# A change to a kernel

A Trainium2 kernel in raw Bass. Each change is traced through the code before it is run; then its result is given, and at the end why.

## The inputs

From the reference program:

~~~python
D_MODEL = 1024
BATCH = 1
SEQ = 256
DEPTH = 2
MEM_LEN = 256
HEAD_DIM = 64
ROPE_THETA = 10000.0
NORM_EPS = 1e-6
BLOCK = 128
SWA_HEADS = 8
SWA_KV_HEADS = 2
SWA_WINDOW = 128
MLA_HEADS = 8
MLA_Q_RANK = 384
MLA_KV_RANK = 256
MLA_NOPE_DIM = 64
MLA_ROPE_DIM = 32
MLA_V_DIM = 64
A_Q = SWA_HEADS * HEAD_DIM
A_KV = SWA_KV_HEADS * HEAD_DIM
EVEN_IN = A_Q + 2 * A_KV + MLA_Q_RANK + MLA_KV_RANK + MLA_ROPE_DIM
EVEN_SPLITS = [A_Q, A_Q + A_KV, A_Q + 2 * A_KV, A_Q + 2 * A_KV + MLA_Q_RANK,
               A_Q + 2 * A_KV + MLA_Q_RANK + MLA_KV_RANK]
EVEN_OUT = SWA_HEADS * HEAD_DIM + MLA_HEADS * MLA_V_DIM
DIL_HEADS = D_MODEL // HEAD_DIM
DIL_PATTERNS = ((128, 1), (512, 4), (2048, 16))
X_HEADS = 4
X_HEAD_DIM = 128
FFN_HIDDEN = -(-8 * D_MODEL // (3 * 256)) * 256
GRID_W = 64
CTX_LEN = 256
EPS = 1e-6
POOL_WINDOWS = (2, 4, 8, 16)
POOL_GROUPS = 4
POOL_GROUP_DIM = D_MODEL // 16
POOL_WIDTH = POOL_GROUPS * POOL_GROUP_DIM
SGU_CHUNK = 128
SGU_HEADS = 4
NA_KH = 8
def setup_inputs(seed=0):
    out = dict(first_inputs(seed))
    for name, value in second_inputs(seed + 1).items():
        if name != "x":
            out[name + "_2"] = value
    return out
def setup_inputs(seed=0):
    import zlib
    import numpy as np
    out = dict(_drawn_inputs(seed))
    spreads = {}
    factors = {'l0_mix_norm': 8.0,
     'l0_sinks': 7.463,
     'l0_q_norm': 8.0,
     'l0_kv_norm': 8.0,
     'l0_x_norm': 8.0,
     'l0_mem_norm': 8.0,
     'l0_ffn_norm': 6.231,
     'l1_mix_norm': 8.0,
     'l1_x_norm': 8.0,
     'l1_mem_norm': 8.0,
     'l1_ffn_norm': 6.571,
     'ctx_2': 21.48,
     'pool_scale_2': 2.708,
     'na_rpb_2': 7.528,
     'c_ctx_2': 8.0}
    for name, (base, spread) in spreads.items():
        noise = np.random.default_rng([zlib.crc32(name.encode()), seed]).standard_normal(out[name].shape)
        drawn = base * np.exp(spread * noise) if base else spread * noise
        out[name] = jnp.asarray(drawn.astype(out[name].dtype))
    for name, factor in factors.items():
        out[name] = (out[name] * factor).astype(out[name].dtype)
    return out
~~~

## The kernel

This version passes the check below. Parts that the changes do not touch are left out, as marked.

~~~python
from contextlib import ExitStack
import numpy as np
import concourse.bass as bass
from concourse import mybir
F32 = mybir.dt.float32
F32R = mybir.dt.float32r
I32 = mybir.dt.int32
ACT = mybir.ActivationFunctionType
ALU = mybir.AluOpType
AX = mybir.AxisListType
P = 128
D = 1024
KD = D // P
S = 256
# ... lines 15 to 20 left out
BANK = 512
SLOT = 2048
NRAW = 2
# ... lines 24 to 40 left out
        for name, rows in vecs:
# ... lines 42 to 107 left out
def build(nc, A, out):
    vcol = vec_columns()
    ctx = ExitStack()
    with ctx:
        def sb(name, shape, dt=F32):
            return ctx.enter_context(nc.sbuf_tensor(name, shape, dt))
        def sem(name):
            return ctx.enter_context(nc.semaphore(name))
        XC = sb("resid", [P, KD, 2 * S])
        AT = sb("normed", [P, 2, KD, 2 * S], F32R)
        HR = sb("inner", [P, 2, 4096], F32R)
        RAW = sb("raw", [P, NRAW, SLOT])
        WH = sb("w_high", [P, NSPLIT, SLOT], F32R)
        WL = sb("w_low", [P, NSPLIT, SLOT], F32R)
        WK = sb("work", [P, 6400])
        BIAS = sb("bias", [P, NB, NA_H, S])
# ... lines 124 to 126 left out
        SM = sb("scores", [P, 3, BANK])
# ... lines 128 to 131 left out
        MODC = sb("mod", [P, 96, 2])
        MGAIN = sb("mgain", [P, 2, KD, 2])
        SILC = sb("silc", [P, KD, 32])
# ... lines 135 to 138 left out
        PSACC = [ctx.enter_context(nc.psum_tensor(f"acc{i}", [P, BANK], F32)) for i in range(4)]
        PSS = [ctx.enter_context(nc.psum_tensor(f"pss{i}", [P, BANK], F32)) for i in range(2)]
        PST = ctx.enter_context(nc.psum_tensor("pst", [P, BANK], F32))
        PSO = ctx.enter_context(nc.psum_tensor("pso", [P, BANK], F32))
        SKEW = nc.dram_tensor("skew", [2, 120, 64, 127], F32, kind="Internal").ap()
        def const(name, rows=P):
            lo, hi = CONST_COLS[name]
            return CST[0:rows, lo:hi]
        ident, ones = const("ident"), const("ones")
        def view(t, base, shape, p0=0, p1=P):
            n = 1
            for x in t.shape[1:]:
                n *= x
            dims, step = [], 1
            for k in reversed(shape):
                dims.insert(0, [step, k])
                step *= k
            assert base + step <= n
            return bass.AP(tensor=t[:].tensor, offset=p0 * n + base, ap=[[n, p1 - p0]] + dims)
        def wk(base, *shape, **kw):
            return view(WK, base, shape, **kw)
        class Pair:
            def __init__(self, high, low):
                self.high, self.low = high, low
# ... lines 163 to 168 left out
        at_pair = Pair(AT[:, 0], AT[:, 1])
# ... lines 170 to 192 left out
        vs = wk(2048, 4, S)
        pool_a = wk(3072, NB, 4, S)
# ... lines 195 to 201 stand in the diff
        wpool = view(MASK, 1024, (2, P))
        ot = hr(0, 8, S)
# ... lines 204 to 208 left out
        order = []
        def kp(w):
            return w.rearrange("(k p) n -> p k n", p=P)
        def part(src, base, n, at=0):
            return (base, n, at, src)
        def unit(*parts, words=SLOT, split=True):
            order.append((split, words, parts))
        def full(w, cols=256):
            kt = w.shape[0] // P
# ... lines 218 to 221 left out
        def modulation(n):
# ... lines 223 to 229 stand in the diff
            n = FFN2 // P * T // 2048
# ... lines 231 to 244 left out
        unit(part(kp(A["l0_w_ukv"]), 0, 1024))
        for l in range(2):
# ... lines 247 to 275 stand in the diff
                unit(part(w[:, :, c:c + 256], 0, 256))
            for b, (name, kt) in enumerate(BR):
# ... lines 278 to 282 left out
            for kind, c in ffn2_turns(T):
# ... lines 284 to 289 stand in the diff
                        unit(part(kp(A["w_ff2_2"][l])[:, tiles * c:tiles * (c + 1), m:m + cols], 0, cols))
# ... lines 291 to 301 left out
        slot_of, landed, total = {}, {}, [0] * NRAW
# ... lines 303 to 307 left out
        def two_blocks(q, k, scale, mask, v, dst, dv, h, sink=None):
# ... lines 309 to 313 left out
        swa_tasks = [two_blocks(halves(q_t(4, S), h, 0, S), swa_k[64 * (h % 2):64 * (h % 2) + 64, h // 4, :],
                                64 ** -0.5, swa, [va[:, b, 64 * (h // 4):64 * (h // 4) + 64] for b in range(NB)],
                                ot.tiles(h // 2, h // 2 + 1), 64, h, sink=h) for h in range(SWA_H)]
        mla_tasks = [two_blocks(mq[0:96, h, :], mk[0:96, h, :], 96 ** -0.5, causal,
                                [mv[:, b, 64 * h:64 * h + 64] for b in range(NB)],
                                ot.tiles(4 + h // 2, 5 + h // 2), 64, h) for h in range(MLA_H)]
        dil_tasks = [two_blocks(halves(q_t(8, S), h, 0, S), halves(k_t(8, S), h, 0, S), 64 ** -0.5, dil,
                                [v_dil[:, b, 64 * h:64 * h + 64] for b in range(NB)],
                                ot.tiles(h // 2, h // 2 + 1), 64, h) for h in range(DIL_H)]
        x_tasks = [two_blocks(q_t(4, S)[:, h, :], k_t(4, S)[:, h, :], 128 ** -0.5, None,
                              [v_x[:, b, P * h:P * h + P] for b in range(NB)], ot.tiles(h, h + 1), P, h)
                   for h in range(X_H)]
        def na_tasks(l):
            T = 2 * S if l == 0 else S
            q, k = q_t(4, T), k_t(4, 2 * S)
            tasks = [dict(q=[halves(q, h, P * b, P * b + P)],
# ... lines 330 to 332 left out
                          dst=ot_na(T).tiles(h // 2, h // 2 + 1).tokens(0, S) if h % 2 and b else None)
# ... lines 334 to 339 left out
        first_in = sem("first_in")
        x_in, mem_in, ctx_in = sem("x_in"), sem("mem_in"), sem("ctx_in")
        masks_in = sem("masks_in")
        angles = sem("angles")
        w_full = [sem(f"w_full{i}") for i in range(NRAW)]
# ... lines 345 to 350 stand in the diff
        chain = {e: sem("chain_" + e) for e in ("act", "dve", "pool")}
        sq_done = sem("sq_done")
        val_done = sem("val_done")
        high_done = sem("high_done")
        stored = sem("stored")
# ... lines 356 to 366 left out
        o_full = sem("o_full")
        o_free = sem("o_free")
# ... lines 369 to 371 left out
        skew_w = sem("skew_w")
        bias_in = sem("bias_in")
        sgu_in = sem("sgu_in")
        b2_in = sem("b2_in")
        pad_zero = sem("pad_zero")
# ... lines 377 to 382 stand in the diff
            per = BANK // T
            return [list(range(i, min(i + per, m))) for i in range(0, m, per)]
        def arrive(eng):
            eng.drain().then_inc(phase, 1)
# ... lines 387 to 407 left out
        def mem_chunks():
            return chunks(at_pair.tokens(S, 2 * S), KD, S)
# ... lines 410 to 416 stand in the diff
                fence(pe, st)
# ... lines 418 to 428 left out
            def bank():
                g = st["acc"]
                st["acc"] += 1
                if g >= 4:
                    pe.wait_ge(acc_free[g % 4], g // 4)
                return PSACC[g % 4]
# ... lines 435 to 466 left out
            def project(n, src, T=S, ready=None, m=2, kt=KD):
                for i in range(n):
                    turned(grid(take(kt, m * P), kt, m * P), [P * j for j in range(m)], src, kt, T, ready=ready)
                    used()
            def values(n, src=None, blocks=(0, 1), ready=None):
                for i in range(n):
# ... lines 473 to 512 stand in the diff
                for k in range(nt):
                    st["sq"] += 1
                    pe.wait_ge(sq_done, st["sq"])
                    ins = mm(b[:, 0:T], ones, sq[:, k, 0:T], start=k == 0, stop=k == nt - 1)
                ins.then_inc(acc_full, 1)
            def rotate(raw, rot, name):
                first_rotated[name] = st["acc"]
                for r in raw:
                    b = bank()
                    p0, n = r.start_partition(), r.shape[0]
                    for j in range(r.shape[1]):
# ... lines 524 to 533 stand in the diff
                        pe.wait_ge(s_free, i - 1)
                    at = 0
                    for q, keys in zip(t["q"], t["keys"]):
                        for k in keys:
# ... lines 538 to 550 stand in the diff
                        pe.wait_ge(t_copied, i)
                    for q in range(t["nq"]):
                        for kb in range(t["kb"]):
                            at = (t["kb"] * q + kb) * P
# ... lines 555 to 564 stand in the diff
                                 start=kb == 0, stop=kb == t["kb"] - 1)
                    ins.then_inc(o_full, 1)
# ... lines 567 to 574 stand in the diff
                st["store"] += -(-KD // per)
# ... lines 576 to 595 left out
# ... lines 596 to 602 stand in the diff
                    project(1, at_pair, ready=ready)
# ... lines 604 to 631 left out
                    for t in range(NB):
                        c = slice(P * t, P * t + P)
                        b = bank()
                        product(b[:].rearrange("p (h d) -> p h d", h=8),
                                [((ckvn.high[:, k, c], ckvn.low[:, k, c]), (heads(wh, k), heads(wl, k)))
                                 for k in range(2)]).then_inc(acc_full, 1)
                    used()
# ... lines 639 to 655 stand in the diff
                project(1, at_pair.tokens(S, 2 * S))
# ... lines 657 to 693 stand in the diff
# ... lines 694 to 743 left out
                ready = by_tile(T)
                project(4, at_pair, T, ready=ready)
                mean_square(sq2 if T == 2 * S else sq1, KD, T)
# ... lines 747 to 755 stand in the diff
# ... lines 756 to 760 left out
            for t in range(NB):
                for j in range(2):
# ... lines 763 to 765 left out
                    ins.then_inc(acc_full, 1)
            assert st["unit"] == len(order)
        @block.gpsimd
        def _(pool):
# ... lines 770 to 785 stand in the diff
# ... lines 786 to 788 left out
            def attention(tasks):
                for t in tasks:
                    i = st["task"]
                    pool.wait_ge(inv_done, i + 1)
                    p = SM[:, i % 3, 0:S]
# ... lines 794 to 799 stand in the diff
                                      ap=[[126, 64], [15 * 64 * 127, NA_H], [1, 64]])
                        dst = BIAS[64 * (r % 2):64 * (r % 2) + 64, r // 2, :, 64 * i:64 * i + 64]
                        pool.dma_start(dst, src).then_inc(bias_in, 16)
                pool.wait_ge(bias_in, 16 * 16 * (l + 1))
                win = const("window")
# ... lines 805 to 811 stand in the diff
            rope(mla_raw, cos_mla, first_rotated["mla"])
            go()
# ... lines 814 to 819 stand in the diff
            attention(dil_tasks)
# ... lines 821 to 823 left out
            for l in range(2):
# ... lines 825 to 831 left out
                attention(na_tasks(l))
# ... lines 833 to 839 stand in the diff
# ... lines 840 to 848 left out
            def bank():
                g = st["acc"]
                st["acc"] += 1
                act.wait_ge(acc_full, g + 1)
                return PSACC[g % 4], acc_free[g % 4]
            def split(n=1):
                for _ in range(n):
                    s = st["split"]
                    if s >= len(split_ids):
                        return
                    st["split"] += 1
                    u = split_ids[s]
                    act.wait_ge(w_full[slot_of[u]], landed[u])
                    if s >= NSPLIT:
                        act.wait_ge(*split_free[s - NSPLIT])
                    nw = order[u][1]
                    nc.scalar.activation(WH[:, s % NSPLIT, 0:nw], RAW[:, slot_of[u], 0:nw], ACT.Copy)\
                        .then_inc(w_high, 1)
            def copy_out(dst, src=lambda b: b[:, 0:BANK]):
                b, free = bank()
                nc.scalar.activation(dst, src(b), ACT.Copy).then_inc(free, 1)
            def residual(n):
                st["res"] = list(range(st["acc"], st["acc"] + n))
                st["acc"] += n
# ... lines 873 to 882 left out
            def tmp_like(i, d):
                return view(TMP, BANK * (i % 2), tuple(d.shape[1:]))
# ... lines 885 to 897 left out
            def attention(tasks):
                first = st["task"]
                def probs(j):
                    act.wait_ge(t_full, j + 1)
                    if j >= 2:
                        act.wait_ge(o_full, j - 1)
                    nc.scalar.activation(PT[:, j % 2, :], PST[:], ACT.Copy).then_inc(t_copied, 1)
                def output(j):
                    d = tasks[j - first]["dst"]
                    if d is not None:
                        st["lot"] += 1
                        highs([d], ready=(o_free, st["lot"]))
                for t in tasks:
                    i = st["task"]
                    act.wait_ge(max_done, i + 1)
                    n = BANK // t["nq"]
                    for j in range(t["nq"]):
                        s = SM[:, i % 3, n * j:n * j + n]
                        ins = nc.scalar.activation(s, s, ACT.Exp, bias=STAT[:, i % 3, j:j + 1],
                                                   accum_out=STAT[:, i % 3, 4 + j:5 + j])
                    if t["sink"] is not None:
                        ins = nc.scalar.activation(STAT[:, i % 3, 2:4], STAT[:, i % 3, 0:2], ACT.Exp,
                                                   bias=SINK[:, 0, t["sink"]:t["sink"] + 1])
                    ins.then_inc(exp_done, 1)
                    if i > first:
                        probs(i - 1)
                    if i > first + 2:
                        output(i - 3)
                    st["task"] += 1
# ... lines 927 to 939 stand in the diff
# ... lines 940 to 947 left out
            st["res"] = mem_banks
# ... lines 949 to 958 stand in the diff
                    copy_out(swa_raw[0], shape2)
# ... lines 960 to 1001 left out
# ... lines 1002 to 1007 stand in the diff
# ... lines 1008 to 1011 left out
# ... lines 1012 to 1018 stand in the diff
                first = st["res"]
# ... lines 1020 to 1034 left out
                for i in range(2):
                    copy_out(q_t(4, S)[:, 2 * i:2 * i + 2, :], shape2)
# ... lines 1037 to 1059 stand in the diff
                                act.wait_ge(stored, st["store"])
                            nc.scalar.activation(SM[:, i % 2, :], b[:], ACT.Silu).then_inc(free, 1)
                            st["sig"] += 1
                            split()
# ... lines 1064 to 1087 stand in the diff
                for g in range(4):
                    lo = 64 * (g % 2)
                    act.dma_start(wpool[lo:lo + 64, g // 2, lo:lo + 64], A["w_pool_2"][l, g]).then_inc(b2_in, 16)
                act.dma_start(sgu_b, A["sgu_b_2"][l:l + 1].rearrange("o h p -> o (h p)")).then_inc(b2_in, 16)
# ... lines 1092 to 1153 left out
                for kind, c in ffn2_turns(T):
                    if kind == "in":
                        for m in range(0, tiles, 2):
                            for n in banks(2, T):
                                b, free = bank()
                                g, i = st["acc"] - 1, st["sig"]
                                if m or c or n[0]:
                                    act.wait_ge(stored, st["store"])
                                nc.scalar.activation(SM[:, i % 2, :], b[:], ACT.Relu).then_inc(relu_done, 1)
                                st["sig"] += 1
# ... lines 1164 to 1169 stand in the diff
            squares(XC, sq1, KD, S, res=True)
# ... lines 1171 to 1175 left out
            act.drain().then_inc(chain["act"], 1)
            act.wait_ge(chain["act"], 2)
            act.dma_start(out[0].rearrange("(b p) d -> p b d", p=P), out_nat).then_inc(out_sem, 16)
            act.wait_ge(out_sem, 16)
            assert st["split"] == len(split_ids)
# ... lines 1181 to 1187 stand in the diff
            def link(ins):
                st["chain"] += 1
                ins.then_inc(chain["dve"], 1)
                dve.wait_ge(chain["dve"], st["chain"])
            def bank():
                g = st["acc"]
                st["acc"] += 1
                dve.wait_ge(acc_full, g + 1)
                return PSACC[g % 4], acc_free[g % 4]
            def own(free):
                dve.wait_ge(free, (st["acc"] - 1) // 4 + 1)
            def split(n=1):
                for _ in range(n):
                    s = st["split"]
                    if s >= len(split_ids):
                        return
                    st["split"] += 1
                    u = split_ids[s]
                    dve.wait_ge(w_high, s + 1)
                    nw = order[u][1]
                    V.tensor_tensor(WL[:, s % NSPLIT, 0:nw], RAW[:, slot_of[u], 0:nw],
                                    WH[:, s % NSPLIT, 0:nw].bitcast(F32), ALU.subtract).then_inc(w_low, 1)
                    raw_free[u] = (w_low, s + 1)
            def tmp_like(i, d):
                return view(TMP, BANK * (i % 2), tuple(d.shape[1:]))
            def low():
                i, d = pending.pop(0)
                dve.wait_ge(high_done, i + 1)
                V.tensor_tensor(d.low, tmp_like(i, d.low), d.high.bitcast(F32), ALU.subtract).then_inc(stored, 1)
# ... lines 1217 to 1277 left out
            def memory(l, lo=0, hi=4):
                gain = vcol[f"l{l}_mem_norm"]
                for n, d in list(enumerate(mem_chunks()))[lo:hi]:
# ... lines 1281 to 1284 left out
                        ins = V.tensor_scalar(t[:, j, :], memn[:, k, :], VEC[:, gain + k:gain + k + 1], None, ALU.mult)
# ... lines 1286 to 1292 stand in the diff
                four = lambda a: a.rearrange("p (j c) -> p j c", c=4)
                for s in range(2):
                    cols = b[:].rearrange("p (c j r) -> p j c r", c=4, r=32)[:, 0:n // 2, :, s]
                    ins = V.tensor_tensor(four(MODC[:, m:m + 2 * n, s]), cols, four(VEC[:, bm:bm + 2 * n]), ALU.add)
                ins.then_inc(free, 1)
                st["mod"] += n
# ... lines 1299 to 1330 left out
            def attention(tasks):
                first = st["task"]
# ... lines 1333 to 1342 left out
                def output(i):
                    t = tasks[i - first]
# ... lines 1345 to 1355 stand in the diff
                    if i >= 3:
# ... lines 1357 to 1372 left out
                        ins = V.tensor_scalar(nmax, nmax, SINK[:, 1, h:h + 1], None, ALU.min)
# ... lines 1374 to 1386 stand in the diff
            link(V.tensor_copy(posf, TMP[:, 0, 0:S].bitcast(I32)))
# ... lines 1388 to 1405 left out
            split(NSPLIT)
# ... lines 1407 to 1413 stand in the diff
                    split()
# ... lines 1415 to 1432 left out
                else:
                    split(12)
                    st["acc"] += 12
                    go()
# ... lines 1437 to 1448 stand in the diff
                split(4)
# ... lines 1450 to 1465 stand in the diff
                        for m in range(0, tiles, 2):
# ... lines 1467 to 1473 left out
                            V.tensor_tensor(TMP[:, i % 2, :], SM[:, st["sig"] % 2, :], b[:], ALU.mult).then_inc(free, 1)
                            st["sig"] += 1
# ... lines 1476 to 1488 stand in the diff
                for which in range(2):
                    gcol = vcol[f"norm{which + 1}_g_2"] + 8 * l
                    for s in range(2):
                        m = 48 * l + 24 * which + 8
# ... lines 1493 to 1503 stand in the diff
                nb = T // P
# ... lines 1505 to 1566 left out
                for kind, c in ffn2_turns(T):
                    if kind == "in":
                        for m in range(0, tiles, 2):
                            for n in banks(2, T):
# ... lines 1571 to 1574 left out
                                V.tensor_tensor(TMP[:, i % 2, :], SM[:, st["sig"] % 2, :], b[:], ALU.mult)\
                                    .then_inc(free, 1)
                                st["sig"] += 1
# ... lines 1578 to 1583 stand in the diff
# ... lines 1584 to 1591 left out
        def _(sp):
            for at, i in enumerate(landing):
                if at >= NRAW:
                    sp.wait_ge(*raw_free[landing[at - NRAW]])
                for base, n, col, src in order[i][2]:
                    kt = src.shape[1]
# ... lines 1598 to 1619 left out
~~~

## The check

Each version is built for the chip and then run in the instruction-level simulator with its race detector on. The run must end, and the outputs must be finite and agree with the reference within bounds. A version can fail by a data race, a semaphore race, a deadlock, NaN or inf, wrong values, a read of memory that it has not written, or a refusal by the build. The simulator fills memory that was never written with NaN and refuses most reads of bytes that still belong to an earlier tile.

## Change 1, to the kernel above

~~~diff
--- before.py
+++ after.py
@@ -195,7 +195,7 @@
         po = wk(5120, 2, 2 * S)
         y_t = lambda T: wk(0, KD, T)
         out_nat, out_t = wk(0, NB, D), wk(2048, KD, S)
-        lines = view(SM, 0, (2, 127), p1=120)
+        lines = wk(0, 2, 127, p1=120)
         sgu_b = SM[0:1, 0, :]
         sgu_t = view(MASK, 0, (4, P))
         raw_sgu = view(MASK, 512, (4, P))
@@ -223,7 +223,7 @@
             for l, c in mod_units[len(mod_used):len(mod_used) + n]:
                 unit(part(kp(A["w_mod_2"][l])[:, :, c:c + 256], 0, 256), split=False)
                 mod_used.append(1)
-        MOD_SWA, MOD_X, MOD_FFN, MOD_MIX, MOD_DIL, MOD_FINAL, MOD_POOL = 8, 4, 4, 8, 8, 4, 4
+        MODS = 8
         FFN_CHUNKS = [(0, 8), (8, 8), (16, 6)]
         ffn_turns = [("in", 0), ("in", 1), ("out", 0), ("in", 2), ("out", 1), ("out", 2)]
         def ffn2_turns(T):
@@ -247,29 +247,26 @@
             n = f"l{l}_"
             if l:
                 full(A["l1_w_qkv"])
-            modulation(MOD_DIL if l else MOD_SWA)
+            modulation(MODS)
             full(A[n + "w_out"])
             full(A[n + "w_xkv"])
             full(A[n + "w_xq"])
-            modulation(MOD_X)
             full(A[n + "w_xo"], 512)
-            modulation(MOD_FFN)
             for kind, c in ffn_turns:
                 first, tiles = FFN_CHUNKS[c]
                 if kind == "in":
                     for m in range(first, first + tiles, 2):
                         for name in ("w_gate", "w_up"):
                             unit(part(kp(A[n + name])[:, :, P * m:P * m + 256], 0, 256))
+                        if c < 2:
+                            modulation(1)
                 else:
                     for m in range(0, D, 256):
                         unit(part(kp(A[n + "w_down"])[:, first:first + tiles, m:m + 256], 0, 256), words=tiles * 256)
-            modulation(MOD_FINAL if l else MOD_MIX)
         BR = (("w_pool_out_2", 2), ("w_sgu_out_2", 2), ("w_attn_out_2", 4))
         for l in range(2):
             T = 2 * S if l == 0 else S
             w = kp(A["w_in_2"][l])
-            if l == 0:
-                modulation(MOD_POOL)
             for c in range(0, 768, 256):
                 unit(part(w[:, :, c:c + 256], 0, 256))
             for c in range(768, 2304, 256):
@@ -284,6 +281,8 @@
                 if kind == "in":
                     for m in range(P * tiles * c, P * tiles * (c + 1), 256):
                         unit(part(kp(A["w_ff1_2"][l])[:, :, m:m + 256], 0, 256))
+                        if l == 0:
+                            modulation(1)
                 else:
                     cols = SLOT // tiles
                     for m in range(0, D, cols):
@@ -345,6 +344,7 @@
         w_high = sem("w_high_done")
         w_low = sem("w_low_done")
         w_free = sem("w_free")
+        rows_copied = sem("rows_copied")
         acc_full = sem("acc_full")
         acc_free = [sem(f"acc_free{i}") for i in range(4)]
         phase = sem("phase")
@@ -377,6 +377,7 @@
         out_sem = sem("out_sem")
         split_free = {}
         first_rotated = {}
+        ffn_split = []
         raw_free = {}
         block = ctx.enter_context(nc.Block())
         def banks(m, T):
@@ -410,7 +411,8 @@
         FIRST = 4
         @block.tensor
         def _(pe):
-            st = {"phase": 0, "acc": 0, "unit": 0, "split": 0, "task": 0, "sq": 0, "lot": 0, "freed": 0, "store": 0}
+            st = {"phase": 0, "acc": 0, "unit": 0, "split": 0, "task": 0, "sq": 0, "lot": 0, "freed": 0, "store": 0,
+                  "lots": 0}
             mm = nc.tensor.matmul
             waited = [0]
             def go():
@@ -473,40 +475,28 @@
                     straight(grid(take(KD, 256), KD, 256), 256, src or at_pair, KD, list(blocks), ready)
                     used()
             class Modulation:
-                def __init__(self, n):
-                    assert n % 2 == 0 and n <= 8
-                    self.n, self.i, self.b = n, 0, bank() if n else None
-                def step(self, n=1):
-                    for _ in range(min(n, self.n - self.i)):
-                        u = st["unit"]
-                        assert not order[u][0]
-                        st["unit"] += 1
-                        pe.wait_ge(w_full[slot_of[u]], landed[u])
-                        w = RAW[:, slot_of[u], :].rearrange("p (k n) -> p k n", k=KD)
-                        r, c = 32 * (self.i // 2), 256 * (self.i % 2)
-                        for k in range(KD):
-                            ins = mm(self.b[r:r + 32, c:c + 256], SILC[:, k, :], w[:, k, :],
-                                     start=k == 0, stop=k == KD - 1)
-                        self.i += 1
-                        if self.i < self.n:
-                            ins.then_inc(w_free, 1)
-                            st["freed"] += 1
-                            raw_free[u] = (w_free, st["freed"])
-                        else:
-                            ins.then_inc(acc_full, 1)
-                            raw_free[u] = (acc_full, st["acc"])
-                            st["mod_bank"] = st["acc"] - 1
-                def end(self):
-                    self.step(self.n)
-            def modulation(n):
-                Modulation(n).end()
-            def modulation_columns(n):
-                g, rows = st["mod_bank"], 16 * n
-                pe.wait_ge(acc_free[g % 4], g // 4 + 1)
+                def __init__(self, b):
+                    self.i, self.b = 0, b
+                def step(self):
+                    u = st["unit"]
+                    assert not order[u][0] and self.i < MODS
+                    st["unit"] += 1
+                    pe.wait_ge(w_full[slot_of[u]], landed[u])
+                    w = RAW[:, slot_of[u], :].rearrange("p (k n) -> p k n", k=KD)
+                    r, c = 32 * (self.i // 2), 256 * (self.i % 2)
+                    for k in range(KD):
+                        ins = mm(self.b[r:r + 32, c:c + 256], SILC[:, k, :], w[:, k, :],
+                                 start=k == 0, stop=k == KD - 1)
+                    self.i += 1
+                    ins.then_inc(w_free, 1)
+                    st["freed"] += 1
+                    raw_free[u] = (w_free, st["freed"])
+            def modulation_columns():
+                st["lots"] += 1
+                pe.wait_ge(rows_copied, st["lots"])
                 b = bank()
                 for c in range(4):
-                    ins = nc.tensor.transpose(b[:, P * c:P * c + rows], SM[0:rows, 2, P * c:P * c + P],
-                                              ident[0:rows, 0:rows])
+                    ins = nc.tensor.transpose(b[:, P * c:P * c + P], SM[:, 2, P * c:P * c + P], ident)
                 ins.then_inc(acc_full, 1)
             def mean_square(sq, nt, T):
                 b = bank()
@@ -524,10 +514,9 @@
                         ins = mm(b[p0:p0 + n, S * j:S * j + S], rot[p0:p0 + n, p0:p0 + n], r[:, j, :],
                                  start=True, stop=True)
                     ins.then_inc(acc_full, 1)
-            def attention(tasks, nmod=0):
+            def attention(tasks, mod=None):
                 first = st["task"]
                 last = first + len(tasks)
-                mod = Modulation(nmod)
                 def scores(i):
                     t = tasks[i - first]
                     if i >= 2:
@@ -538,13 +527,8 @@
                             ins = mm(PSS[i % 2][:, at:at + S], q, k, start=True, stop=True)
                             at += S
                     ins.then_inc(s_full, 1)
-                scores(first)
-                scores(first + 1)
-                for i in range(first, last):
+                def turn(i):
                     t = tasks[i - first]
-                    if i + 2 < last:
-                        scores(i + 2)
-                    mod.step()
                     pe.wait_ge(p_done, i + 1)
                     pe.wait_ge(p_done_dve, i + 1)
                     if i >= 1:
@@ -555,10 +539,13 @@
                             to = (t["nq"] * kb + q) * P
                             ins = nc.tensor.transpose(PST[:, to:to + P], SM[:, i % 3, at:at + P], ident)
                     ins.then_inc(t_full, 1)
+                def output(i):
+                    t = tasks[i - first]
                     pe.wait_ge(t_copied, i + 1)
-                    if st["lot"] > 0 and (i == first or tasks[i - first - 1]["dst"] is not None):
-                        pe.wait_ge(o_free, st["lot"])
+                    if st["lot"] > 1 and (i == first or tasks[i - first - 1]["dst"] is not None):
+                        pe.wait_ge(o_free, st["lot"] - 1)
                     lo, dv, c = t["out"]
+                    c += S * (st["lot"] % 2)
                     n = P * t["nq"]
                     for kb in range(t["kb"]):
                         ins = mm(PSO[lo:lo + dv, c:c + n], t["v"][kb], PT[:, i % 2, n * kb:n * kb + n],
@@ -567,8 +554,17 @@
                     if t["dst"] is not None:
                         st["lot"] += 1
                         st["store"] += 1
-                if nmod:
-                    mod.end()
+                scores(first)
+                scores(first + 1)
+                for i in range(first, last):
+                    if i + 2 < last:
+                        scores(i + 2)
+                    if mod and (i - first) % (len(tasks) // MODS) == 0:
+                        mod.step()
+                    turn(i)
+                    if i > first:
+                        output(i - 1)
+                output(last - 1)
                 st["task"] = last
             def by_tile(T):
                 base, per = st["store"], BANK // T
@@ -596,7 +592,6 @@
             for l in range(2):
                 if l:
                     mean_square(sq1, KD, S)
-                    modulation_columns(MOD_MIX)
                 ready = by_tile(S)
                 st["store"] += 4
                 if l == 0:
@@ -639,17 +634,17 @@
                     go()
                     rotate(mla_raw, const("rot_mla"), "mla")
                     go()
-                    attention(swa_tasks + mla_tasks, MOD_SWA)
+                    attention(swa_tasks + mla_tasks, Modulation(PSACC[3]))
                 else:
                     project(8, at_pair, ready=ready)
                     values(4)
                     go()
                     rotate(dil_raw, const("rot64"), "dil")
                     go()
-                    attention(dil_tasks, MOD_DIL)
+                    attention(dil_tasks, Modulation(PSACC[3]))
                 need(st["store"])
                 project(1, ot)
-                modulation_columns(MOD_DIL if l else MOD_SWA)
+                modulation_columns()
                 project(3, ot)
                 project(1, at_pair.tokens(S, 2 * S))
                 mean_square(sq1, KD, S)
@@ -657,37 +652,34 @@
                 values(2, blocks=(2, 3))
                 project(2, at_pair, ready=by_tile(S))
                 go()
-                attention(x_tasks, MOD_X)
+                attention(x_tasks)
                 need(st["store"])
-                project(1, ot, m=4, kt=4)
-                modulation_columns(MOD_X)
-                project(1, ot, m=4, kt=4)
-                modulation(MOD_FFN)
+                project(2, ot, m=4, kt=4)
                 mean_square(sq1, KD, S)
-                modulation_columns(MOD_FFN)
                 ready = by_tile(S)
                 done = {}
+                mod = Modulation(PSO)
+                ffn_split.append(st["split"])
                 for kind, c in ffn_turns:
                     tiles = FFN_CHUNKS[c][1]
                     if kind == "in":
-                        project(tiles, at_pair, ready=ready)
+                        for m in range(0, tiles, 2):
+                            project(2, at_pair, ready=ready)
+                            if c < 2:
+                                mod.step()
+                            elif m == 0:
+                                modulation_columns()
                         st["store"] += tiles // 2
                         done[c] = st["store"]
                     else:
                         need(done[c])
                         project(4, hidden(c, S), kt=tiles)
-                modulation(MOD_FINAL if l else MOD_MIX)
             mean_square(sq1, KD, S)
-            modulation_columns(MOD_FINAL)
             go()
             for l in range(2):
                 T = 2 * S if l == 0 else S
                 blocks = list(range(T // P))
-                if l == 0:
-                    modulation(MOD_POOL)
                 mean_square(sq2, KD, 2 * S)
-                if l == 0:
-                    modulation_columns(MOD_POOL)
                 ready = by_tile(2 * S)
                 values(1, blocks=blocks, ready=ready)
                 project(1, at_pair, T)
@@ -747,9 +739,17 @@
                 ready = by_tile(T)
                 tiles = 2048 // T
                 done = {}
+                mod = Modulation(PSO)
                 for kind, c in ffn2_turns(T):
                     if kind == "in":
-                        project(tiles // 2, at_pair, T, ready=ready)
+                        for m in range(tiles // 2):
+                            project(1, at_pair, T, ready=ready)
+                            if l == 0:
+                                if mod.i == MODS:
+                                    mod = Modulation(PSS[0])
+                                mod.step()
+                        if l == 0 and mod.i == MODS:
+                            modulation_columns()
                         st["store"] += tiles * T // BANK
                         done[c] = st["store"]
                     else:
@@ -770,16 +770,20 @@
             st = {"phase": 0, "rot": 0, "task": 0, "acc": 0}
             go = lambda: fence(pool, st)
             nc.gpsimd.memset(EPSC[:], EPS).then_inc(pad_zero, 1)
-            nc.gpsimd.memset(lines, 0.0).then_inc(pad_zero, 1)
             nc.gpsimd.memset(SILC[:], 0.0).then_inc(pad_zero, 1)
-            pool.wait_ge(pad_zero, 3)
-            for l in range(2):
-                pool.dma_start(lines[:, l, 48:79],
-                               A["na_rpb_2"][l].rearrange("h r c -> (h r) c")).then_inc(skew_w, 16)
-            pool.wait_ge(skew_w, 32)
-            for l in range(2):
-                src = bass.AP(tensor=SM[:].tensor, offset=127 * l, ap=[[3 * BANK, 120], [0, 64], [1, 127]])
-                pool.dma_start(SKEW[l], src).then_inc(skew_w, 16)
+            def skew():
+                pool.wait_ge(o_full, st["task"])
+                nc.gpsimd.memset(lines, 0.0).then_inc(pad_zero, 1)
+                pool.wait_ge(pad_zero, 3)
+                for l in range(2):
+                    pool.dma_start(lines[:, l, 48:79],
+                                   A["na_rpb_2"][l].rearrange("h r c -> (h r) c")).then_inc(skew_w, 16)
+                pool.wait_ge(skew_w, 32)
+                for i in range(16):
+                    pool.wait_ge(w_low, ffn_split[0] + 2 * i)
+                    l, j = i // 8, i % 8
+                    src = bass.AP(tensor=WK[:].tensor, offset=127 * l, ap=[[6400, 120], [0, 8], [1, 127]])
+                    pool.dma_start(SKEW[l][:, 8 * j:8 * j + 8, :], src).then_inc(skew_w, 16)
             def rope(raw, cosv, acc):
                 for i, r in enumerate(raw):
                     pool.wait_ge(acc_full, acc + i + 1)
@@ -794,6 +798,8 @@
                     nc.gpsimd.tensor_scalar(p, p, STAT[:, i % 3, 6:7], None, ALU.mult).then_inc(p_done, 1)
                     st["task"] += 1
             def bias(l):
+                if l == 0:
+                    pool.wait_ge(skew_w, 16 * 18)
                 for r in range(4):
                     for i in range(4):
                         src = bass.AP(tensor=SKEW.tensor, offset=(l * 120 + i + 7 - r) * 64 * 127 + 63,
@@ -805,7 +811,6 @@
                 every = bass.AP(tensor=win.tensor, offset=win.offset, ap=[list(win.ap[0]), [0, NB * NA_H], [1, S]])
                 flat = view(BIAS, 0, (NB * NA_H, S))
                 nc.gpsimd.tensor_tensor(flat, flat, every, ALU.add)
-            pool.wait_ge(skew_w, 64)
             go()
             rope(swa_raw, cos64, first_rotated["swa"])
             go()
@@ -814,6 +819,7 @@
             attention(swa_tasks + mla_tasks)
             go()
             attention(x_tasks)
+            skew()
             go()
             rope(dil_raw, cos64, first_rotated["dil"])
             go()
@@ -833,7 +839,8 @@
             go()
         @block.scalar
         def _(act):
-            st = {"phase": 0, "chain": 0, "acc": 0, "task": 0, "sig": 0, "split": 0, "store": 0, "res": [], "lot": 0}
+            st = {"phase": 0, "chain": 0, "acc": 0, "task": 0, "sig": 0, "split": 0, "store": 0, "res": [], "lot": 0,
+                  "mods": 0}
             go = lambda: fence(act, st)
             for done, src, dst in (
                     (first_in, bass.AP(tensor=A["positions"].tensor, offset=0, ap=[[0, P], [1, S]]),
@@ -927,13 +934,15 @@
                 probs(st["task"] - 1)
                 for j in range(max(first, st["task"] - 3), st["task"]):
                     output(j)
-            def modulation_rows(n):
-                copy_out(SM[0:16 * n, 2, :], lambda b: b[0:16 * n, :])
+            def modulation_rows(b):
+                st["mods"] += MODS
+                act.wait_ge(w_free, st["mods"])
+                nc.scalar.activation(SM[:, 2, :], b[:], ACT.Copy).then_inc(rows_copied, 1)
             def turned_in(dst):
                 st["res"] = list(range(st["acc"], st["acc"] + 4))
                 for j in range(4):
                     copy_out(dst[:, 2 * j:2 * j + 2, :], shape2)
-            act.wait_ge(pad_zero, 3)
+            act.wait_ge(pad_zero, 2)
             b, free = bank()
             nc.scalar.activation(VEC[:, 0:117], b[:, 0:117], ACT.Copy)
             nc.scalar.activation(VEC[:, 128:244], b[:, 128:244], ACT.Copy).then_inc(free, 1)
@@ -949,10 +958,8 @@
             squares(memt, sq1, KD, S, res=True)
             for l in range(2):
                 if l:
-                    modulation_rows(MOD_MIX)
                     squares(XC, sq1, KD, S, res=True)
                     root(KD, S)
-                    st["acc"] += 1
                     highs(chunks(at_pair.tokens(0, S), KD, S))
                     highs(mem_chunks())
                 if l == 0:
@@ -1002,6 +1009,7 @@
                     go()
                     attention(swa_tasks + mla_tasks)
                 else:
+                    act.wait_ge(skew_w, 16 * 18)
                     for dst in dil_raw:
                         copy_out(dst, shape2)
                         split()
@@ -1012,7 +1020,7 @@
                     st["acc"] += 8
                     go()
                     attention(dil_tasks)
-                modulation_rows(MOD_DIL if l else MOD_SWA)
+                modulation_rows(PSACC[3])
                 residual(1)
                 split()
                 st["acc"] += 1
@@ -1037,23 +1045,17 @@
                     split()
                 go()
                 attention(x_tasks)
-                modulation_rows(MOD_X)
-                residual(2)
-                split()
-                st["acc"] += 1
-                first = st["res"]
-                residual(2)
-                split()
-                st["res"] = first + st["res"]
+                residual(4)
+                split(2)
                 squares(XC, sq1, KD, S, res=True)
-                modulation_rows(MOD_FFN)
                 root(KD, S)
-                st["acc"] += 1
                 highs(chunks(at_pair.tokens(0, S), KD, S))
                 for kind, c in ffn_turns:
                     tiles = FFN_CHUNKS[c][1]
                     if kind == "in":
                         for m in range(0, tiles, 2):
+                            if c == 2 and m == 2:
+                                st["acc"] += 1
                             b, free = bank()
                             i, g = st["sig"], st["acc"]
                             if m or c:
@@ -1064,24 +1066,21 @@
                             st["acc"] += 1
                             highs([hidden(c, S).tiles(m, m + 2)], ready=(acc_free[g % 4], g // 4 + 1))
                             split()
+                            if (c, m) == (1, 6):
+                                modulation_rows(PSO)
                     else:
                         residual(4)
                         split(4)
-            modulation_rows(MOD_FINAL)
             squares(XC, sq1, KD, S, res=True)
             root(KD, S)
-            st["acc"] += 1
             go()
             for l in range(2):
                 T = 2 * S if l == 0 else S
                 if l == 0:
                     squares(XC, sq2, KD, 2 * S)
-                    modulation_rows(MOD_POOL)
                 else:
                     squares(XC, sq2, KD, 2 * S, res=True)
                 root(KD, 2 * S)
-                if l == 0:
-                    st["acc"] += 1
                 highs(chunks(at_pair, KD, 2 * S))
                 act.dma_start(raw_sgu, A["sgu_w_2"][l].rearrange("h p q -> p h q")).then_inc(sgu_in, 16)
                 act.wait_ge(pad_zero, 4 + l)
@@ -1164,6 +1163,9 @@
                                 highs([hidden(c, T).tiles(m + n[0], m + n[-1] + 1)],
                                       ready=(acc_free[g % 4], g // 4 + 1))
                             split()
+                        if l == 0 and c % 4 == 3:
+                            modulation_rows(PSS[0] if c == 7 else PSO)
+                            st["acc"] += 1
                     else:
                         residual(8 * T // BANK)
                         split(D * tiles // SLOT)
@@ -1181,7 +1183,7 @@
         @block.vector
         def _(dve):
             st = {"phase": 0, "chain": 0, "acc": 0, "task": 0, "rot": 0, "sig": 0, "split": 0, "store": 0, "mod": 0,
-                  "relu": 0}
+                  "relu": 0, "lot": 0, "added": 0}
             go = lambda: fence(dve, st)
             V = nc.vector
             pending = []
@@ -1286,7 +1288,8 @@
                     ins.then_inc(val_done, 1)
                     pending.append((i, d))
                 flush()
-            def modulation(n):
+            def modulation():
+                n = MODS
                 b, free = bank()
                 m = 2 * st["mod"]
                 bm = vcol["b_mod_2"] + m
@@ -1345,11 +1348,11 @@
                     if t["dst"] is not None:
                         dve.wait_ge(o_full, i + 1)
                         n = room()
-                        V.tensor_copy(tmp_like(n, t["dst"].high), PSO[:, 0:S].rearrange("p (a n) -> p a n", a=1))\
+                        c = S * (st["lot"] % 2)
+                        st["lot"] += 1
+                        V.tensor_copy(tmp_like(n, t["dst"].high), PSO[:, c:c + S].rearrange("p (a n) -> p a n", a=1))\
                             .then_inc(o_free, 1)
                         pending.append((n, t["dst"]))
-                    elif pending:
-                        low()
                 for t in tasks:
                     i = st["task"]
                     dve.wait_ge(s_full, i + 1)
@@ -1374,13 +1377,13 @@
                     ins.then_inc(max_done, 1)
                     if i > first:
                         inverse(i - 1)
-                    if i > first + 1:
-                        output(i - 2)
+                    if i > first + 2:
+                        output(i - 3)
                     st["task"] += 1
                 n = st["task"]
                 inverse(n - 1)
-                output(n - 2)
-                output(n - 1)
+                for i in range(n - 3, n):
+                    output(i)
                 flush()
             dve.wait_ge(first_in, 16 * FIRST)
             posf, turns = SM[:, 1, 0:S], SM[:, 1, S:2 * S]
@@ -1407,7 +1410,6 @@
             for l in range(2):
                 norm(XC, chunks(at_pair.tokens(0, S), KD, S), S, vcol[f"l{l}_mix_norm"])
                 if l:
-                    modulation(MOD_MIX)
                     memory(1)
                 if l == 0:
                     st["acc"] += 8 + 1
@@ -1437,12 +1439,11 @@
                     rope(dil_raw, sin64)
                     go()
                     attention(dil_tasks)
-                st["acc"] += 1
                 for m in banks(8, S):
                     residual_bank(m, None, S)
                     split()
                     if m[0] == 0:
-                        modulation(MOD_DIL if l else MOD_SWA)
+                        modulation()
                 st["acc"] += 1
                 split()
                 norm(XC, chunks(at_pair.tokens(0, S), KD, S), S, vcol[f"l{l}_x_norm"], halfway=split)
@@ -1450,16 +1451,11 @@
                 st["acc"] += 3 + 2
                 go()
                 attention(x_tasks)
-                st["acc"] += 1
                 for i in range(2):
                     for m in banks(8, S)[2 * i:2 * i + 2]:
                         residual_bank(m, None, S)
                     split()
-                    if i == 0:
-                        modulation(MOD_X)
-                st["acc"] += 1
                 norm(XC, chunks(at_pair.tokens(0, S), KD, S), S, vcol[f"l{l}_ffn_norm"])
-                modulation(MOD_FFN)
                 for kind, c in ffn_turns:
                     tiles = FFN_CHUNKS[c][1]
                     if kind == "in":
@@ -1476,13 +1472,13 @@
                             pending.append((i, d))
                             flush()
                             split()
+                            if (c, m) == (2, 0):
+                                modulation()
                     else:
                         for m in banks(8, S):
                             residual_bank(m, None, S)
                             split()
-                st["acc"] += 1
             plain_norm(XC, XC[:, :, 0:S], vcol["final_norm"])
-            modulation(MOD_FINAL)
             go()
             for l in range(2):
                 T = 2 * S if l == 0 else S
@@ -1493,11 +1489,7 @@
                         ins = V.scalar_tensor_tensor(MGAIN[:, which, :, s], MODC[:, m:m + 8, s],
                                                      1.0, VEC[:, gcol:gcol + 8], ALU.add, ALU.mult)
                         link(ins)
-                if l == 0:
-                    st["acc"] += 1
                 mod_norm(l, 0, 2 * S)
-                if l == 0:
-                    modulation(MOD_POOL)
                 split(3)
                 st["acc"] += 2 * T // BANK + len(banks(2, T)) + 2 * T // BANK + 1
                 go()
@@ -1578,6 +1570,8 @@
                                 pending.append((i, hidden(c, T).tiles(m + n[0], m + n[-1] + 1)))
                                 flush()
                             split()
+                        if l == 0 and c % 4 == 3:
+                            modulation()
                     else:
                         nu = D * tiles // SLOT
                         nbk = 8 * T // BANK
~~~

### Trace

1. Hunks in order.
- `lines` moves from SM to WK words 0..253, partitions 0..119.
- The `MOD_*` sizes become `MODS = 8`. Modulation units in `order` move behind gate/up pairs with c < 2 and behind each `w_ff1_2` unit of l == 0.
- New semaphore `rows_copied`, list `ffn_split`, counters `lots`, `mods`, `lot`.
- PE `Modulation` takes a bank: PSACC[3], PSO or PSS[0]. `w_free` is incremented at every step. `modulation_columns` waits on `rows_copied`.
- PE attention is split into `turn` and `output`, with output one task late. PSO is used in two halves of 256 columns, and the `o_free` wait is one lot looser.
- PE FFN loops step modulation.
- Pool: `skew()` runs after `x_tasks`, paced by `w_low`, with 16 stores into SKEW.
- ACT: `modulation_rows(b)`, `pad_zero` 2, a `skew_w` wait, changed `acc` counts.
- DVE: `modulation()` uses 8 units, output runs three tasks late, PSO is read by half.

2. Are units consumed in the listed order? An FFN pair lists gate, up, mod; PE runs `project(2, ...)` then `mod.step()`. Chunks 0 and 1 have 4 pairs each, giving 8 steps. In attention, 16 // 8 = 2, so steps fall on tasks 0, 2, ..., 14, again 8. In the second half, T = 512 gives tiles = 4, two units per chunk. The switch to PSS[0] when `mod.i == MODS`, with ACT choosing PSS[0] at c == 7 and PSO at c == 3, fits eight chunks and 16 steps. In all 6 lots of 8 make 48 units, and 6 lots of 16 columns fill MODC's 96. The order closes.

3. Does ACT read a complete bank? Each lot makes 8 `w_free` increments, and `act.wait_ge(w_free, st["mods"])` waits for 8, 16, ..., 48. Rows 32*(i//2), columns 256*(i%2) cover 128 by 512, so `b[:]` is fully written before the copy. SM slot 2 is free in the FFN, which uses `i % 2`. After attention, ACT has already run `probs` for the last task, so its transposes are done. `modulation_columns` then waits for `rows_copied`. That closes the operands of the transpose.

4. Do the bank counts stay equal? In FFN1 PE takes the columns bank after the two banks of (2, 0). ACT skips one at (2, 2) before `bank()`, and DVE takes `modulation()` after (2, 0). In FFN2 all three act after the c % 4 == 3 chunk. After attention PE takes project(1), columns, project(3); DVE takes the first residual bank then `modulation()`; ACT has `residual(1)`, skips one, and continues. These agree.

5. Can the first `project(1, ot)` after attention land in PSACC[3] while ACT reads it? That depends on `acc` modulo 4. The starting counts of layer 0 are left out, so this is not decided here.

6. Skew counts. `pad_zero` reaches 2 from EPSC and SILC and 3 from `lines`; later ACT waits are 4 + l. `skew_w`: 2 loads make 32, 16 stores add 256, total 288 = 16 * 18, matching both waits. `ffn_split` is filled by the tensor block, traced before gpsimd. The largest pace value is `ffn_split[0] + 30`; FFN layer 0 has 22 + 12 = 34 split units, so DVE reaches it with no pool help before the next fence. No deadlock from this.

7. Who else touches WK words 0..253 then? `pool.wait_ge(o_full, st["task"])` follows every PE read of x attention operands. The next printed writer, `copy_out(dst, shape2)` for `dil_raw`, waits `skew_w` 288. Whether `sq1` lies there is in lines left out; no finding.

8. Attention slots. PT[i % 2]: `probs(j)` waits `o_full` j - 1, so output j - 2 is done. PST: `turn(i)` waits `t_copied` i. DVE's output(i-3) needs PE output(i-3), issued in PE trip i-2, whose inputs come from earlier DVE trips. No cycle appears in the printed lines.

9. PSO: is the DVE copy of lot L - 1 ordered against the first write of lot L? PE waits only `pe.wait_ge(o_free, st["lot"] - 1)` when the lot is above 1. For lot 1 there is no wait at all; for lot 2 it waits for one copy, lot 0.
PSO is one tensor `[P, BANK]` of 512 fp32, so 2 KiB, exactly one bank. Lot 0 uses columns 0..255 and lot 1 uses 256..511 of that same bank.

10. Could another chain order them? Take `x_tasks`, where dv = 128 covers all partitions and each task ends a lot. PE `output(i)` needs `t_copied` i + 1. ACT does `probs(i)` in trip i + 1 (or after the last task), after `max_done` i + 2. PE therefore knows of DVE max(i+1), and through `p_done` of `inverse(i)`. The DVE copy of task i - 1 is issued in DVE trip i + 2, after max(i+2) and inverse(i+1). Nothing in those waits makes that copy finish before PE's `output(i)`.
In reverse, `dve.wait_ge(o_full, i + 1)` lets the copy of task i - 1 start at `o_full` = i, when `output(i)` may not yet have run. DVE's inverse(i+1) needs exp(i+1), which ACT issues before `probs(i)`, so it gives no order after `output(i)` either. The two are unordered both ways.

11. Do disjoint columns excuse it? The Trainium skill's PSUM page says a TensorE write and a VectorE read of one bank and quadrant at once raise an error even at disjoint columns, and that guarding goes by bank and quadrant. The x outputs write all four quadrants and the copy reads all four. The bytes are disjoint, so a byte-only detector would miss it; a bank rule catches it. The removed wait, `o_free` at `st["lot"]`, was what separated them.

12. `start=True` on the second half clears bits over the bank, but the earlier lot's accumulation has ended and data is kept, so no values change from that.

13. Weighing: the counts, units and skew hand-off close where printed. The bank parity of step 5 and the place of `sq1` stay open. The clear fault is PE writing one half of PSO while DVE may read the other half, from the first swa lots on, since lot 1 has no `o_free` wait. The forecast is a PSUM bank conflict, reported as a data race; the remaining chance of a pass is that the detector goes by bytes only.

Verdict before the run: it fails with a data race (chance of passing: 45 in 100).

### Result

The version failed with a data race.

~~~text
PsumBankConflict: PSUM bank conflict (core 0): DVE READ(pso) and the earlier PE WRITE(pso) both use PSUM bank 7, partitions 0-31, and nothing orders them: the earlier instruction is PE instruction #604 and engine DVE is only synchronized with PE instructions through #596.
Prior Instruction I-759 :  PE Matmult out=[dt.float32@pso_set+256:[[512, 64], [1, 256]]] in=[dt.float32@probs_t_set+256:[[1024, 128], [1, 256]], dt.float32@work_set+1664:[[6400, 128], [1, 64]]] start_tensor_calc=False stop_tensor_calc=True tile_size=(128, 64) tile_position=(0, 0)  update:S[o_full]++1
Current Instruction I-17500 : DVE TensorCopy wait:S[stored]>=10 out=[dt.float32@tmp_set+512:[[1024, 128], [1, 256]]] in=[dt.float32@pso_set:[[512, 128], [1, 256]]]  update:S[o_free]++1
~~~

## Trying a fix

Steps 9 to 11 found this fault. The DVE TensorCopy reads `pso` columns 0 to 255 while PE #604 has written the half at 256; both use bank 7, partitions 0-31, and DVE knows PE only through #596. No bank is spare, so the full `o_free` count must return. Step 5's open bank also gets a wait.

~~~diff
--- before.py
+++ after.py
@@ -543,6 +543,6 @@
                     t = tasks[i - first]
                     pe.wait_ge(t_copied, i + 1)
-                    if st["lot"] > 1 and (i == first or tasks[i - first - 1]["dst"] is not None):
-                        pe.wait_ge(o_free, st["lot"] - 1)
+                    if st["lot"] > 0 and (i == first or tasks[i - first - 1]["dst"] is not None):
+                        pe.wait_ge(o_free, st["lot"])
                     lo, dv, c = t["out"]
                     c += S * (st["lot"] % 2)
@@ -644,4 +644,5 @@
                     attention(dil_tasks, Modulation(PSACC[3]))
                 need(st["store"])
+                pe.wait_ge(rows_copied, st["lots"] + 1)
                 project(1, ot)
                 modulation_columns()
~~~

Each new lot now waits for the previous copy. The tightest case is x attention: PE `output(i)` waits for a copy in DVE trip i + 2, whose inputs `scores(i + 2)`, `turn(i - 1)` and `output(i - 1)` PE issues earlier, so no cycle shows. The `rows_copied` wait needs only finished modulation steps and the end of ACT's attention. The remaining risk is a later fault hidden so far: the skew lines in WK, or work buffers whose lines are left out. Chance of passing: 72 in 100.

The patched version passed the check.

The run confirms that the patched program passes the simulator and its race detector; it was not run on a chip. The restored `o_free` wait cures the fault and gives up the overlap of a lot's copy with the next lot's output, so the halves of `PSO` now serve no purpose.

"No bank is spare, so the full `o_free` count must return" is false: all eight are allocated, but the printed attention leaves `PSACC` banks idle. The `rows_copied` wait guards a clash resting on left-out counts; no run tested it alone, and it may be unneeded order.

## Why change 1 failed

The Trainium skill's PSUM page decides the case: TensorE and VectorE have to be kept apart by bank and quadrant, not by address. Before the change, PE waited for `o_free` at `st["lot"]` before the first write of each lot, so every earlier copy had completed.

The result on a chip could be harmed: that page measures a TensorE write overlapping a VectorE read in one bank and quadrant as `PSUM_COLLISION`, with wrong data read.

The trace in hindsight. Steps 9 to 11 decided it: the missing `o_free` wait, no other chain, and one bank despite disjoint columns.

Step 10 stops at `inverse(i)`, and the printed waits reach one task further. Except for the last output, PE runs `turn(i+1)` before `output(i)`, and that waits `p_done` i + 2, hence `inverse(i+1)`. The copy of task i - 1 comes after that on DVE, so the conclusion stands.

The result settles step 11's doubt: the detector goes by bank. It leaves step 5 open, which rested on left-out counts. The patched version orders `project(1, ot)` after ACT's copy, so its pass does not show whether the fixed bank `PSACC[3]` would have clashed without that wait. For step 7, the passing run reported nothing about `sq1` and the skew lines in WK.

To carry over. When a change splits one PSUM bank into column halves for double buffering and loosens the wait between the engines, check that TensorE's write and the other engine's read are still ordered per bank and quadrant, because disjoint columns do not separate them.
